# Transformer layer: retention, gated convolution and product-key expert feed-forward

A Trainium2 kernel in raw Bass, and a series of changes to it. Each change is traced through the code, then its result is given.

The kernel runs one layer over eight prompt tiles of 128 tokens and one 32-token `SAMPLE` tile: norm, projections, retention and short convolution, output projection, then 128 expert steps per prompt tile and 32 for the sample. A loop over `TOTAL` = 1056 steps drives the engines: ACT applies the activation and scales a row of `ring`, and the PE accumulates it into `expert_sum`. Most other work is written as generators that yield slot numbers, and `advance` issues each piece when the loop reaches its slot. Buffers such as `qkvg`, `x1`, `qT`, `conv_out` and the PSUM tensors `tp`, `mm` and `x1_ps` are shared by several stages. Order between engines comes only from semaphores, whose wait values are often computed by counting scheduled slots, as in `turns_before` and `scores_before`.

## The inputs

The reference program's inputs, by name, type and shape:

~~~text
x_prompt: float32 [1, 1024, 1024]
x_sample: float32 [1, 32, 1024]
state_ret: float32 [1, 1, 4, 128, 128]
state_conv: float32 [1, 1, 2, 512]
norm_mix_g: float32 [1, 1024]
w_in: float32 [1, 1024, 3584]
conv_w: float32 [1, 3, 512]
w_out: float32 [1, 1024, 1024]
norm_ffn_g: float32 [1, 1024]
peer_wq: float32 [1, 1024, 2048]
peer_keys1: float32 [1, 8, 128, 128]
peer_keys2: float32 [1, 8, 128, 128]
peer_u: float32 [1, 16384, 1024]
peer_v: float32 [1, 16384, 1024]
norm_final_g: float32 [1024]
~~~

## The kernel

This version passes the check below. Parts that the changes do not touch are left out, as marked.

~~~python
from contextlib import ExitStack
import concourse.bass as bass
from concourse import mybir
F32 = mybir.dt.float32
I32 = mybir.dt.int32
U32 = mybir.dt.uint32
ALU = mybir.AluOpType
ACT = mybir.ActivationFunctionType
AX_X = mybir.AxisListType.X
P = 128
D = 1024
KC = D // P
SEQ = 1024
DEC = 32
TOK = SEQ + DEC
TILES = SEQ // P
SAMPLE = TILES
H = 4
RET = H * P
CH = (D - RET) // P
PH = 8
BLK = 2 * PH
NK = 128
TOPK = 16
STEPS = PH * TOPK
QUADS = P // DEC
TOTAL = TILES * STEPS + STEPS // QUADS
RING = 7
BUFFERS = 3
UNIT = 256
RET_UNITS = 4 * RET // UNIT
CONV_UNITS = 3 * CH
EPS = 1e-6
LOWEST = -3.0e38
GROUPS = [(0, 1), (2, 3, 4), (5, 6, 7, SAMPLE)]
FIRST = -2 * STEPS
LAST = TOTAL + 16
FIRST_USE = [FIRST + 24, 47, 354]
RET_EVERY = [4, 3, 3]
CONV_EVERY = 4
MIX_AT = [FIRST + 60, 128, 460]
MIX_EVERY = 21
PASS_EVERY = 16
LATER = (4, 7, SAMPLE)
KEPT = RET // P
QUADS_AT = 7 * STEPS + 40
QUADS_IN = 0
def rows_of(t):
    return P if t < SAMPLE else DEC
def group_of(t):
    return [j for j, tiles in enumerate(GROUPS) if t in tiles][0]
def width(j):
    return sum(rows_of(t) for t in GROUPS[j])
def column(t):
    return P * (t - GROUPS[group_of(t)][0])
def place(t):
    return GROUPS[group_of(t)].index(t)
def first_use_at(j):
    return FIRST_USE[j]
def conv_at(j):
    return first_use_at(j) + RET_EVERY[j] * RET_UNITS * (1 if j == 0 else len(GROUPS[j]))
def mix_at(t):
    return 4 if t == 1 else MIX_AT[group_of(t)] + MIX_EVERY * place(t)
def out_at(t):
    j = group_of(t)
    after = mix_at(SAMPLE) + 22 + 10 * place(t) if j == 2 else mix_at(t) + 22
    return max(after, conv_at(j) + CONV_EVERY * CONV_UNITS + 2 + 10 * place(t))
def x_turn_at(t):
    if t < 2:
        return first_use_at(0) - 4 + 16 * t
    return {2: 37, 3: 45, 4: 49}.get(t, first_use_at(2) - 7 + 4 * place(t))
def x_root_at(t):
    return x_turn_at(t) - 3 if t < 2 else x_turn_at(GROUPS[group_of(t)][0]) - 3
def x1_root_at(t):
    return {2: mix_at(4) + 16, 3: out_at(4) + 10, 5: out_at(6) + 10, 7: out_at(SAMPLE) + 10}.get(t, out_at(t) + 10)
def end_of(t):
    return min((t + 1) * STEPS, TOTAL)
def sum_root_at(t):
    return {0: mix_at(2) + 16}.get(t, end_of(t) + 3)
def residual_stays(t):
    return t < 4
def sums_before_x1(t):
    return t - 2
def outs_before_back(t):
    return sum(out_at(u) <= end_of(t) for u in range(TILES + 1))
def sums_before_out(t):
    return sum(end_of(u) < out_at(t) for u in range(TILES + 1))
TURNS = [(x_turn_at(t), t, "x") for t in range(TILES + 1)]
TURNS += [(out_at(0) + 10, 0, "first"), (mix_at(1) + 23, 0, "xn"), (out_at(1) + 13, 1, "xn")]
for j in range(1, len(GROUPS)):
    TURNS += [(out_at(GROUPS[j][-1]) + 12 + 3 * place(t), t, "xn") for t in GROUPS[j]]
TURNS.sort()
def x_turn(t):
    return [x[1:] for x in TURNS].index((t, "x"))
def last_turn_at(j):
    return max(x[0] for x in TURNS if group_of(x[1]) == j and x[2] == "xn")
PASSES = [(0, 0, (0,), -130, 4, 0), (0, 1, (0,), -106, 4, 0), (0, 2, (0,), 12, 3, 1), (0, 3, (0,), 22, 2, 1)]
PASSES += [(0, h, (0, 1), 45 + 14 * (h - 4), 3, 0) for h in range(4, PH)]
PASSES += [(0, h, (1,), 98 + 7 * h, 3, 0) for h in range(4)]
for j in range(1, len(GROUPS)):
    PASSES += [(j, h, GROUPS[j], last_turn_at(j) + 5 + PASS_EVERY * h, 2, 0) for h in range(PH)]
SCORED = {(2, 3, 4): [(2, 0), (4, 2), (3, 7)], (5, 6, 7, SAMPLE): [(5, 0), (7, 2), (SAMPLE, 4), (6, 7)],
          (0, 1): [(0, 0), (1, 7)], (0,): [(0, 0)], (1,): [(1, 0)]}
SCORES = [(h, t) for _, h, tiles, *_ in PASSES for t, _ in SCORED[tiles]]
def score(h, t):
    return SCORES.index((h, t))
def pass_of(h, t):
    return [n for n, p in enumerate(PASSES) if p[1] == h and t in p[2]][0]
def pass_end(n):
    return PASSES[n][3] + -(-2 * KC // PASSES[n][4])
def copy_at(n):
    return pass_end(n) + (PASSES[n][4] == 2)
def keys_at(h, t):
    n = pass_of(h, t)
    return copy_at(n) + 1 + dict(SCORED[PASSES[n][2]])[t]
def scores_at(h, t):
    return keys_at(h, t) + (1 if PASSES[pass_of(h, t)][4] > 2 else 2)
def choose_at(h, t):
    if (h, t) == (1, 0):
        return 0
    if t == SAMPLE:
        return choose_at(PH - 1, t - 1) + 7 * (h + 1)
    return choose_at(PH - 1, t - 1) + 22 + 11 * h if t in LATER else scores_at(h, t) + 1
CHOICES = sorted(SCORES, key=lambda c: choose_at(*c))
PROMPT = [c for c in CHOICES[1:] if c[1] not in LATER]
def pick(h, t):
    return CHOICES.index((h, t))
def prompt(h, t):
    return PROMPT.index((h, t))
def passes_before(slot):
    return sum(p[3] < slot for p in PASSES)
def copies_before(slot):
    return sum(1 + (n == 0 or width(p[0]) > 2 * P) for n, p in enumerate(PASSES) if p[3] < slot)
def copied(n):
    return copies_before(PASSES[n][3] + 1)
def scores_before(slot):
    return sum(keys_at(h, t) < slot for h, t in SCORES)
def turns_before(slot):
    return sum(x[0] < slot for x in TURNS)
# ... lines 140 to 151 left out
USES = [uses_of(j) for j in range(len(GROUPS))]
USES_BEFORE = [sum(len(u) for u in USES[:j]) for j in range(len(GROUPS) + 1)]
def use_at(j, kind, unit, t=None):
    return [x[:3] for x in USES[j]].index((kind, unit, t))
def bank_index(j, q):
    return q % 3 if j == 0 and USES[0][q][3] < 0 else 0
def bank_before(j, q):
    return max((p for p in range(q) if bank_index(j, p) == bank_index(j, q)), default=None)
def taken_at(slot):
    kinds = [x[0] in ("ret", "C") for x in USES[0] if x[3] < slot]
    return sum(kinds), len(kinds) - sum(kinds)
def taken(j, q):
    flat = [x[0] for u in USES[:j] for x in u] + [x[0] for x in USES[j][:q + 1]]
    by_act = flat[-1] in ("ret", "C")
    return "act" if by_act else "dve", sum((k in ("ret", "C")) == by_act for k in flat)
def taken_all(j):
    flat = [x[0] for u in USES[:j + 1] for x in u]
    by_act = sum(k in ("ret", "C") for k in flat)
    return by_act, len(flat) - by_act
STREAM = sorted(
# ... lines 172 to 176 left out
ITEM = {x[2:]: i for i, x in enumerate(STREAM)}
# ... lines 178 to 187 left out
GATES = sorted(((t, first, last) for t in range(TILES + 1) for first, last in batches_of(t)),
               key=lambda b: pick(b[2], b[0]))
def gates_ready(t, h):
    return [n for n, b in enumerate(GATES) if b[0] == t and b[1] <= h <= b[2]][0] + 1
def layer_kernel(nc, xT, x, w_ret, w_conv, w_out, wq, keysT, uv, g_mix, g_ffn, g_fin, conv_par,
                 ret_state, cos_sin, decay_p, decay_s, edge_p, edge_s, block_decay, ident, sel, iota,
                 y, out_ret_p, out_ret_s, out_conv_p, out_conv_s):
    with ExitStack() as ctx:
        def sb(name, shape, dt=F32):
            return ctx.enter_context(nc.sbuf_tensor(name, shape, dt))
        def sem(name):
            return ctx.enter_context(nc.semaphore(name))
# ... lines 200 to 256 left out
        def xn_of_group(j):
            return xn_in[:, 0:KC * width(j)].rearrange("p (k c) -> p k c", k=KC)
        def xnT_of_group(j):
            at = xn_in if j else turn
            return at[:, 0:KC * width(j)].rearrange("p (k c) -> p k c", k=KC)
        def qk_of(t):
            return qkvg[:, t % 3, 0:2 * RET] if t < SAMPLE else x1[:, 2, :]
        def vg_of(t):
            return qkvg[:, t % 3, 2 * RET:] if t < SAMPLE else x1[:, 0, :]
        def squares_of(t):
            return vg_of(3) if t in GROUPS[1] else vg_of(t) if t < SAMPLE else vg_of(7)
        def k_dec_of(t):
            return qk_of(t)[:, 0:RET].rearrange("p (h c) -> p h c", h=H)
        def decayed_of(t):
            return qk_of(t)[:, RET:].rearrange("p (h c) -> p h c", h=H)
        def gatedT_of(t):
            return vg_of(t)[:, RET:].rearrange("p (h c) -> p h c", h=H) if t < SAMPLE else gatedT_s[:, :, :]
        def x1_of(t):
            return x1[:, t % 3, :] if t < SAMPLE else vg_of(5)
        def turned_of(t):
            return xn[:, t, :] if t < 2 else qk_of(t) if t < SAMPLE else vg_of(6)
        def scores_of(t, h):
            if t not in LATER:
                return scores[:, :, :]
            at = qkvg[:, 1, :] if t == SAMPLE else turn
            return at[:, h * 2 * NK:(h + 1) * 2 * NK].rearrange("p (s k) -> p s k", s=2)
        parked = [qkvg[:, 2, 0:D], qkvg[:, 2, D:], xn_in[:, KC * width(0):KC * width(0) + D], xn[:, 1, :]]
        def cs_of(t):
            return state_s[:, 0:2, :] if t == 1 else cs_sb[:, :, :]
        def x_hat_of(t):
            return qk_of(t)
        def x_of(t):
            return x1_of(t) if residual_stays(t) else qk_of(t)
        def residual_in(eng, t):
            eng.wait_ge(x_in[t], 16)
        def state_of(t):
            return state_p if t < SAMPLE else state_s
        expert_sum = ctx.enter_context(nc.psum_tensor("expert_sum", [P, D], F32))
        x1_ps = ctx.enter_context(nc.psum_tensor("x1_ps", [P, D], F32))
        tp = ctx.enter_context(nc.psum_tensor("tp", [P, 2, 512], F32))
        mm = ctx.enter_context(nc.psum_tensor("mm", [P, 2, 512], F32))
        def bank_of(j, q):
            b = bank_index(j, q)
            return expert_sum[:, (b - 1) * 512:b * 512] if b else mm[:, 1, :]
        def pass_width(n):
            return sum(rows_of(t) for t in PASSES[n][2])
        def query_bank(n, s):
            w = pass_width(n)
            if n == 0 and s:
                return x1_ps[:, 0:w]
            return mm[:, PASSES[n][5], s * 2 * P:s * 2 * P + w] if w <= 2 * P else mm[:, s, 0:w]
        def queryT(n, s):
            w = pass_width(n)
            if w <= 2 * P:
                return qT[:, s * 2 * P:s * 2 * P + w]
            return conv_tmp[:, 0, 0:w] if s else qT[:, 0:w]
        def xnT_of_first():
            return qk_of(0).rearrange("p (k c) -> p k c", k=KC)
# ... lines 315 to 327 left out
        last_table = sem("last_table")
        x_ahead_in = {t: sem(f"x_ahead_in{t}") for t in range(4, TILES + 1)}
        ret_in = [sem(f"ret_in{u}") for u in range(RING)]
        stream_in = [sem(f"stream_in{b}") for b in range(BUFFERS)]
        x_in = [sem(f"x_in{t}") for t in range(TILES + 1)]
        cs_in, cs_second_in = sem("cs_in"), sem("cs_second_in")
        state_in = sem("state_in")
        state_out = sem("state_out")
        tails_ready, tails_out = sem("tails_ready"), sem("tails_out")
        x_squared, x_rooted, x_scaled = sem("x_squared"), sem("x_rooted"), sem("x_scaled")
        projected, act_took, dve_took = sem("projected"), sem("act_took"), sem("dve_took")
        TAKEN = dict(act=act_took, dve=dve_took)
        silu_done, rotated, qkT_ready, qkT_copied = (sem("silu_done"), sem("rotated"), sem("qkT_ready"),
                                                     sem("qkT_copied"))
        scores_ready, decayed_ready, ret_ready = sem("scores_ready"), sem("decayed_ready"), sem("ret_ready")
        ret_squared, ret_rooted, gated = sem("ret_squared"), sem("ret_rooted"), sem("gated")
        tanh_done = sem("tanh_done")
        gatedT_ready, gatedT_copied = sem("gatedT_ready"), sem("gatedT_copied")
        wout_done, x1_ready, x1_squared, xn_ready = (sem("wout_done"), sem("x1_ready"), sem("x1_squared"),
# ... lines 347 to 362 left out
        CONSTS = [
            (edge_p_sb[:, :, :], edge_p), (decay_p_sb[:, :, :], decay_p), (iota_sb[:, :], iota),
            (edge_s_sb[:, :, :], edge_s), (decay_s_sb[:, :, :], decay_s),
        ]
        def wait(eng, s, value):
            if value > 0:
                eng.wait_ge(s, value)
        def advance(programs, slot):
            for p in programs:
                while p[1] <= slot:
                    p[1] = next(p[0], LAST + 1)
        def started(*generators):
            return [[g, FIRST - 1] for g in generators]
        def bc(ap, axis, n):
            ap = ap.unsqueeze(axis)
            shape = list(ap.shape)
            shape[axis] = n
            return ap.broadcast_to(shape)
        def x_loaded(eng, t):
            if residual_stays(t):
                residual_in(eng, t)
            else:
                eng.wait_ge(x_ahead_in[t], 16)
        def y_stored(eng, t):
            eng.wait_ge(y_out[t % 3], 16 * (t // 3 + 1))
        def tile_of(g):
            return g // STEPS, g % STEPS
        block = ctx.enter_context(nc.Block())
        @block.sync
        def _(sp):
            def load_first():
                yield FIRST
                sp.dma_start(x1[:, 0, :], x[0:P, :]).then_inc(x_in[0], 16)
                for u in range(RING):
                    sp.dma_start(ring[:, u, :], w_ret[u]).then_inc(ret_in[u], 16)
                    if u == 1:
                        sp.dma_start(x1[:, 1, :], x[P:2 * P, :]).then_inc(x_in[1], 16)
                    if u == 3:
                        sp.dma_start(cs_sb[:, :, :], cos_sin[0:P, :, :]).then_inc(cs_in, 16)
                        for dst, src in CONSTS:
                            sp.dma_start(dst, src).then_inc(consts_in, 16)
                        sp.dma_start(par[:, :, :], conv_par).then_inc(par_in, 16)
            def load_x_ahead(t):
                n, j = rows_of(t), group_of(t)
                yield mix_at(1) + 20 if t == 4 else first_use_at(j) - 22
                if residual_stays(t):
                    wait(sp, sum_started, sums_before_x1(t))
                    sp.dma_start(x1_of(t), x[t * P:(t + 1) * P, :]).then_inc(x_in[t], 16)
                    return
                if t == 4:
                    sp.wait_ge(gated, 2)
                else:
                    sp.wait_ge(x1_ready, GROUPS[j][0])
                    sp.wait_ge(xnT_copied, 2 * turns_before(first_use_at(j) - 22))
                if t == SAMPLE:
                    sp.wait_ge(sum_started, 3)
                    sp.wait_ge(xn_placed, 1)
                sp.dma_start(x_of(t)[0:n, :], x[t * P:t * P + n, :]).then_inc(x_ahead_in[t], 16)
            def used(i):
                kind, j, n = STREAM[i][2:]
                if kind == "wq":
                    return pass_end(j) - 1, queried, 2 * (j + 1)
# ... lines 425 to 457 left out
                sp.dma_start(keys_sb[:, :, :], keysT).then_inc(keys_in, 16)
                sp.dma_start(cs_of(1), cos_sin[P:2 * P, :, :]).then_inc(cs_second_in, 16)
                sp.dma_start(g_fin_sb[:, :], g_fin).then_inc(g_fin_in, 16)
                yield STEPS
                sp.wait_ge(rotated, 2)
                sp.dma_start(state_s[:, :, :], ret_state).then_inc(state_in, 16)
            def load_x(t):
                n = rows_of(t)
                rows = slice(t * P, t * P + n)
                if residual_stays(t):
                    return
                if t == SAMPLE:
                    yield out_at(5) + KC + 2
                    sp.wait_ge(wout_done, 5 + 2)
                elif t in (4, 7):
                    yield end_of(t - 4) + 2
                    sp.wait_ge(sum_started, sums_before_x1(t))
                    wait(sp, xn_placed, t - 4)
                else:
                    yield mix_at(SAMPLE) + 20
                    sp.wait_ge(gated, SAMPLE + 1)
                sp.dma_start(x1_of(t)[0:n, :], x[rows, :]).then_inc(x_in[t], 16)
            def load_cs(t):
                if t < 2:
                    return
                n, r = rows_of(t), place(t)
                yield mix_at(t) - (16 if r else 10)
# ... lines 485 to 491 left out
            def store_states():
# ... lines 493 to 497 left out
                yield mix_at(SAMPLE) + 20
                sp.wait_ge(gated, TILES + 1)
                sp.dma_start(out_ret_p, state_p[:, :, :]).then_inc(state_out, 16)
                sp.dma_start(out_ret_s, state_s[:, :, :]).then_inc(state_out, 16)
# ... lines 502 to 530 left out
        def _(act):
            act.dma_start(ident_sb[:, :], ident).then_inc(ident_in, 16)
            act.dma_start(g_mix_sb[:, :], g_mix).then_inc(g_mix_in, 16)
            act.wait_ge(eps_set, 1)
            act.activation(stat[:, 8:9], eps_sb[:, :], ACT.Sqrt).then_inc(root_table, 1)
            def norm(t):
                n, r = rows_of(t), t
                root = 10 + place(t)
                yield x_root_at(t) - (0 if t < 2 else 3 - place(t))
                x_loaded(act, t)
                wait(act, x1_ready, (0, 1, GROUPS[2][0])[group_of(t)])
                if r == 0:
                    act.wait_ge(root_table, 1)
                else:
                    wait(act, x_scaled, 2 * GROUPS[group_of(t)][0])
                act.activation(squares_of(t)[0:n, :], x_of(t)[0:n, :], ACT.Square,
                               accum_out=stat[0:n, root:root + 1]).then_inc(x_squared, 1)
                yield x_root_at(t)
                act.wait_ge(x_squared, r + 1)
                act.activation(stat[0:n, root:root + 1], stat[0:n, root:root + 1], ACT.Sqrt, bias=eps_sb[0:n, :],
                               scale=1.0 / D).then_inc(x_rooted, 1)
            def projection(j):
                for q, (kind, unit, t, slot) in enumerate(USES[j]):
                    if kind not in ("ret", "C"):
                        continue
                    yield slot if slot in range(4) else slot + (RET_EVERY[j] if kind == "ret" else CONV_EVERY)
                    act.wait_ge(projected, USES_BEFORE[j] + q + 1)
                    bank = bank_of(j, q)
                    if kind == "C":
                        if unit:
                            act.wait_ge(dve_took, taken(j, q - 1)[1])
                        elif j > 1:
                            act.wait_ge(keyed, scores_before(slot) - 1)
                        act.activation(gate_c[:, 0:width(j)], bank[:, 0:width(j)], ACT.Copy).then_inc(act_took, 1)
                        continue
                    n, at = rows_of(t), (unit % 4) * UNIT
                    if unit in (0, 4):
                        wait(act, x1_ready, GROUPS[j][0])
                        if t == SAMPLE and unit:
                            act.wait_ge(sum_started, 4)
                            act.wait_ge(xn_placed, 2)
                    dst = qk_of(t) if unit < 4 else vg_of(t)
                    act.activation(dst[0:n, at:at + UNIT], bank[0:n, 0:UNIT], ACT.Copy).then_inc(act_took, 1)
            def retention(t):
                n, r, j = rows_of(t), t, group_of(t)
# ... lines 576 to 578 left out
                if scores_before(at):
                    act.wait_ge(first_keyed, 2)
                    wait(act, keyed, scores_before(at) - 1)
                act.activation(qT[0:n, :], vg_of(t)[0:n, RET:], ACT.Tanh, scale=0.5).then_inc(tanh_done, 1)
                yield at + 5
                for i in range(2):
                    act.wait_ge(qkT_ready, 2 * r + i + 1)
                    act.activation(qkT[:, i * H:(i + 1) * H, 0:n],
                                   tp[:, i, :].rearrange("p (h c) -> p h c", h=H)[:, :, 0:n],
                                   ACT.Copy).then_inc(qkT_copied, 1)
                yield at + 16
                act.wait_ge(ret_squared, r + 1)
# ... lines 591 to 594 left out
                act.activation(gatedT_of(t)[:, :, 0:n], mm[:, 0, :].rearrange("p (h c) -> p h c", h=H)[:, :, 0:n],
                               ACT.Copy).then_inc(gatedT_copied, 1)
            def out(t):
                n, r, j = rows_of(t), t, group_of(t)
                at = out_at(t)
                yield at + 10
                if r == 0:
# ... lines 602 to 606 left out
                    act.activation(stat[:, 7:8], stat[:, 6:7], ACT.Identity, bias=eps_sb[:, :],
                                   scale=1.0 / D).then_inc(first_squared, 1)
                    act.wait_ge(x1_ready, 1)
                    act.activation(turned_of(t)[:, half:], x1_of(t)[:, half:], ACT.Square,
                                   accum_out=stat[:, 4:5]).then_inc(x1_squared, 1)
# ... lines 612 to 615 left out
                    return
                act.wait_ge(x1_ready, r + 1)
                root = 14 + t
                act.activation(turned_of(t)[0:n, :], x1_of(t)[0:n, :], ACT.Square,
# ... lines 620 to 624 left out
            def turn_round(c):
                slot, t, of = TURNS[c]
                n = rows_of(t)
                if of == "x":
                    return
                if of == "xn":
                    dst = xnT_of_group(group_of(t))[:, :, column(t):column(t) + n]
                else:
                    dst = xnT_of_first()
                for i in range(2):
                    yield slot + 2 + i
                    act.wait_ge(xnT_ready, 2 * c + i + 1)
                    act.activation(dst[:, i * 4:(i + 1) * 4, :],
                                   tp[:, i, :].rearrange("p (h c) -> p h c", h=4)[:, :, 0:n],
                                   ACT.Copy).then_inc(xnT_copied, 1)
            def queries():
                for m, (j, h, tiles, *_) in enumerate(PASSES):
                    yield copy_at(m)
                    act.wait_ge(silu_done, sum(mix_at(t) < copy_at(m) for t in range(TILES + 1)))
                    w = pass_width(m)
                    if m == 0:
                        for s in range(2):
                            act.wait_ge(queried, s + 1)
                            act.activation(queryT(m, s), query_bank(m, s), ACT.Copy).then_inc(query_copied, 1)
                        continue
                    act.wait_ge(queried, 2 * (m + 1))
                    act.wait_ge(first_keyed, 2)
                    wait(act, keyed, score(h, tiles[0]) - 1)
                    if w <= 2 * P:
                        act.activation(qT[:, :].rearrange("p (s c) -> p s c", s=2)[:, :, 0:w],
                                       mm[:, PASSES[m][5], :].rearrange("p (s c) -> p s c", s=2)[:, :, 0:w],
                                       ACT.Copy).then_inc(query_copied, 1)
                    else:
                        for s in range(2):
                            act.activation(queryT(m, s), query_bank(m, s), ACT.Copy).then_inc(query_copied, 1)
            def score_copies():
                for c, (h, t) in enumerate(SCORES):
                    if c == 0:
                        continue
                    n = rows_of(t)
                    yield scores_at(h, t)
                    act.wait_ge(keyed, c)
                    if t not in LATER:
                        wait(act, scores_read, prompt(h, t))
                    act.activation(scores_of(t, h)[0:n, :, :], tp[0:n, c % 2, 0:2 * NK].rearrange("p (s k) -> p s k", s=2),
                                   ACT.Copy).then_inc(keyed_copied, 1)
            def exponentials():
                for t, first, last in GATES:
                    n = rows_of(t)
                    yield choose_at(last, t) + 6
                    act.wait_ge(exp_in, pick(last, t) + 1)
                    g = gate[0:n, t % 5, first * TOPK:(last + 1) * TOPK]
                    act.activation(g, g, ACT.Exp).then_inc(exp_done, 1)
            def quads():
                yield QUADS_AT
                y_stored(act, 6)
                act.wait_ge(xn_ready, SAMPLE + 1)
                for q in range(QUADS):
                    act.activation(xn[q * DEC:(q + 1) * DEC, SAMPLE % 2, :], turned_of(SAMPLE)[0:DEC, :],
                                   ACT.Copy).then_inc(quads_xn, 1)
            def finish(t):
                n = rows_of(t)
                yield end_of(t)
                if t == SAMPLE:
# ... lines 689 to 697 left out
                    return
                act.wait_ge(slot_free, end_of(t))
                act.activation(sum_T[t][:, :, :], expert_sum[:, :].rearrange("p (k t) -> p k t", k=KC),
                               ACT.Copy).then_inc(sum_copied, 1)
                yield end_of(t) + 3
                act.wait_ge(sum_back, t + 1)
                act.activation(xn[0:n, t % 2, :], x1_ps[0:n, :], ACT.Square,
                               accum_out=stat[0:n, 6:7]).then_inc(sum_squared, 1)
                yield sum_root_at(t)
                act.wait_ge(sum_squared, 2 * t + 1)
                act.activation(stat[0:n, 6:7], stat[0:n, 6:7], ACT.Sqrt, bias=eps_sb[0:n, :],
                               scale=1.0 / D).then_inc(sum_squared, 1)
            programs = started(*[finish(t) for t in range(TILES + 1)],
                               *[norm(t) for t in range(TILES + 1)], *[projection(j) for j in range(len(GROUPS))],
                               *[stage(t) for t in range(TILES + 1) for stage in (retention, out)],
                               *[turn_round(c) for c in range(len(TURNS))],
                               queries(), score_copies(), exponentials(), quads())
            for slot in range(FIRST, 0):
                advance(programs, slot)
            for g in range(TOTAL):
                act.wait_ge(dotted, g + 1)
                d = dots[:, g % RING:g % RING + 1]
                act.activation(d, d, ACT.Gelu_apprx_tanh).then_inc(gelu_done, 1)
                t, k = tile_of(g)
                if t == SAMPLE:
                    if k == 0:
# ... lines 724 to 731 left out
                v = ring[:, g % RING, D:2 * D]
                act.activation(v, v, ACT.Copy, scale=w).then_inc(scaled, 1)
                advance(programs, g)
            for slot in range(TOTAL, LAST + 1):
                advance(programs, slot)
        @block.tensor
        def _(pe):
# ... lines 739 to 747 left out
            def projection(j):
                xnj = xn_of_group(j)
                w = width(j)
                for q, (kind, unit, t, slot) in enumerate(USES[j]):
                    yield slot
                    before = bank_before(j, q)
                    if before is not None:
                        who, count = taken(j, before)
                        pe.wait_ge(TAKEN[who], count)
                    elif j:
                        by_act, by_dve = taken_all(j - 1)
                        pe.wait_ge(act_took, by_act)
                        pe.wait_ge(dve_took, by_dve)
                        pe.wait_ge(query_copied, copied(max(m for m, p in enumerate(PASSES) if p[3] < first_use_at(j)
                                                            and (p[5] == 1 or pass_width(m) > 2 * P))))
                    bank = bank_of(j, q)
                    if kind == "ret":
                        if t == GROUPS[j][0] or j == 0:
                            weight = item_in("ret", j, unit, t).rearrange("p (k n) -> p k n", k=KC)
                        n, at = rows_of(t), column(t)
                        for k in range(KC):
                            yield slot if slot in range(4) else slot + k // 3
                            if k in (0, KC // 2):
                                pe.wait_ge(xnT_copied, 2 * x_turn(t) + 1 + k // (KC // 2))
                            ins = pe.matmul(bank[0:n, 0:UNIT], xnj[:, k, at:at + n], weight[:, k, :],
                                            start=(k == 0), stop=(k == KC - 1))
                    else:
                        if unit == 0:
                            pe.wait_ge(xnT_copied, 2 * x_turn(GROUPS[j][-1]) + 2)
                        if unit % 2 == 0:
                            item = item_in("conv", j, unit // 2).rearrange("p (u k n) -> p u k n", u=2, k=KC)
                        for k in range(KC):
                            yield slot + k // 3
                            ins = pe.matmul(bank[:, 0:w], item[:, unit % 2, k, :], xnj[:, k, :],
                                            start=(k == 0), stop=(k == KC - 1))
                    ins.then_inc(projected, 1)
            def retention(t):
# ... lines 785 to 789 left out
                scores_left_tp(scores_before(at))
                wait(pe, xnT_copied, 2 * turns_before(at))
                pe.wait_ge(rotated, r + 1)
                for i in range(2):
# ... lines 794 to 797 left out
                pe.wait_ge(qkT_copied, 2 * r + 2)
                wait(pe, query_copied, copies_before(at))
                for h in range(H):
                    ins = pe.matmul(mm[0:n, 0, h * P:h * P + n], qkT[:, H + h, 0:n], qkT[:, h, 0:n],
# ... lines 802 to 814 left out
                yield at + 18
                pe.wait_ge(gated, r + 1)
                for h in range(H):
                    ins = pe.transpose(mm[:, 0, h * P:h * P + n], ret_o[0:n, h, :], ident_sb[0:n, 0:n])
# ... lines 819 to 825 left out
            def out(t):
                n, r, j = rows_of(t), t, group_of(t)
                at = out_at(t)
                for k in range(KC):
                    yield at + k
                    if k == 0:
                        pe.wait_ge(gatedT_copied, r + 1)
                        pe.wait_ge(dve_took, taken_all(j)[1])
                        wait(pe, x1_ready, r)
                        wait(pe, y_ready, sums_before_out(t))
                    lhsT = gatedT_of(t)[:, k, 0:n] if k < H else conv_out[:, k - H, column(t):column(t) + n]
                    for i in range(2):
# ... lines 838 to 851 left out
            def turn_round(c):
                slot, t, of = TURNS[c]
                n = rows_of(t)
                src = x_hat_of(t) if of == "x" else turned_of(t)
                yield slot
                if c == 0:
                    pe.wait_ge(ident_in, 16)
                if of == "xn":
                    pe.wait_ge(xn_ready, t + 1)
                wait(pe, xnT_copied, 2 * c)
                scores_left_tp(scores_before(slot))
                retained = [t0 for t0 in range(TILES + 1) if mix_at(t0) + 15 <= slot]
                if retained:
                    pe.wait_ge(ret_squared, max(retained) + 1)
                for i in range(2):
                    yield slot + i
                    if of == "x":
                        pe.wait_ge(x_scaled, 2 * t + i + 1)
                    if of == "first":
                        pe.wait_ge(xn_ready if i else xn_half, 1)
                    for k in range(4 * i, 4 * i + 4):
                        ins = pe.transpose(tp[:, i, k % 4 * P:k % 4 * P + n], src[0:n, k * P:(k + 1) * P],
                                           ident_sb[0:n, 0:n])
                    ins.then_inc(xnT_ready, 1)
            def queries():
                for m, (j, h, tiles, slot, pace, _) in enumerate(PASSES):
                    yield slot
                    pe.wait_ge(xnT_copied, 2 * turns_before(slot))
                    if m == 0:
                        pe.wait_ge(keys_in, 16)
                    else:
                        pe.wait_ge(query_copied, copied(m - 1))
                    if j == 0:
                        by_act, by_dve = taken_at(slot)
                        pe.wait_ge(act_took, by_act)
                        pe.wait_ge(dve_took, by_dve)
                    if pass_width(m) > 2 * P:
                        by_act, by_dve = taken_all(j)
                        pe.wait_ge(act_took, by_act)
                        pe.wait_ge(dve_took, by_dve)
                    weight = item_in("wq", m, h).rearrange("p (b k n) -> p b k n", b=2, k=KC)
                    for s in range(2):
                        for k in range(KC):
                            yield slot + (KC * s + k) // pace
                            ins = pe.matmul(query_bank(m, s), weight[:, s, k, :], xnT_of_pass(m)[:, k, :],
                                            start=(k == 0), stop=(k == KC - 1))
                        ins.then_inc(queried, 1)
            def scores_left_tp(n):
                if n:
                    pe.wait_ge(first_read, 2)
                wait(pe, keyed_copied, n - 1)
# ... lines 903 to 930 left out
            def back(t):
                n = rows_of(t)
                yield end_of(t) + 1
                if t < SAMPLE:
                    pe.wait_ge(sum_copied, t + 1)
                pe.wait_ge(x1_ready, outs_before_back(t))
                wait(pe, y_ready, t)
                total_T = sum_T[t] if t < SAMPLE else folded_T
                for c in range(KC):
# ... lines 940 to 950 left out
            for g in range(TOTAL):
                advance(programs, g)
                t, k = tile_of(g)
                if k == 0:
                    n = rows_of(t)
                    pe.wait_ge(xn_ready, t + 1)
                    if t == 0:
                        by_act, by_dve = taken_at(0)
                        pe.wait_ge(act_took, by_act)
                        pe.wait_ge(dve_took, by_dve)
                    wait(pe, sum_copied, t)
                    for c in range(KC):
                        ins = pe.matmul(expert_sum[:, c * P:c * P + n], x1_of(t)[0:n, c * P:(c + 1) * P],
                                        ident_sb[0:n, 0:n], is_transpose=True, start=(c % 4 == 0), stop=False,
                                        skip_group_check=True)
                    ins.then_inc(sum_started, 1)
                pe.wait_ge(scaled, g + 1)
                for c in range(KC):
# ... lines 969 to 975 left out
        def _(dve):
            done = [0]
            def op(ins):
                ins.then_inc(dve_op, 1)
                done[0] += 1
            def settle():
                dve.wait_ge(dve_op, done[0])
# ... lines 983 to 985 left out
            def norm(t):
                n, r, j, c = rows_of(t), t, group_of(t), x_turn(t)
                yield x_turn_at(t) - 1
                dve.wait_ge(x_rooted, r + 1)
                op(dve.reciprocal(stat[0:n, 9:10], stat[0:n, 10 + place(t):11 + place(t)]))
                settle()
                for i in range(2):
                    cols = slice(i * D // 2, (i + 1) * D // 2)
                    dve.tensor_scalar(x_hat_of(t)[0:n, cols], x_of(t)[0:n, cols], stat[0:n, 9:10], None,
                                      ALU.mult).then_inc(x_scaled, 1)
                for i in range(2):
                    yield x_turn_at(t) + 2 + i
                    if r == 0 and i == 0:
                        dve.wait_ge(g_mix_in, 16)
                    wait(dve, projected, USES_BEFORE[j])
                    if j > 1:
                        dve.wait_ge(queried, 2 * passes_before(first_use_at(j)))
                    dve.wait_ge(xnT_ready, 2 * c + i + 1)
                    dve.tensor_tensor(xn_of_group(j)[:, i * 4:(i + 1) * 4, column(t):column(t) + n],
                                      tp[:, i, :].rearrange("p (h c) -> p h c", h=4)[:, :, 0:n],
                                      bc(g_mix_sb[:, i * 4:(i + 1) * 4], 2, n), ALU.mult).then_inc(xnT_copied, 1)
            def conv(j):
# ... lines 1008 to 1011 left out
                for c in range(CH):
# ... lines 1013 to 1038 left out
                        settle()
                    last = j == len(GROUPS) - 1
                    ins = dve.tensor_copy(new_tail[:, c, 0, :], taps[:, prompt:prompt + 2])
                    if sample:
                        ins.then_inc(tails_ready, 1)
                        dve.tensor_copy(new_tail[:, c, 1, :], taps[:, length:length + 2]).then_inc(tails_ready, 1)
                    else:
                        op(ins)
                    yield USES[j][qb][3] + 4
                    dve.wait_ge(projected, USES_BEFORE[j] + qb + 1)
                    for a, b, shift in pieces:
                        ins = dve.tensor_tensor(conv_out[:, c, a:b], bank_of(j, qb)[:, a:b],
                                                conv_y[:, a + shift:b + shift], ALU.mult)
                        if b < w:
                            op(ins)
                    ins.then_inc(dve_took, 1)
            def retention(t):
                n, r, j = rows_of(t), t, group_of(t)
                at = mix_at(t)
# ... lines 1058 to 1071 left out
                dve.wait_ge(act_took, taken(j, use_at(j, "ret", 3, t))[1])
                wait(dve, queried, 2 * passes_before(at))
                wait(dve, gatedT_ready, r)
                settle()
                op(dve.tensor_tensor(rot[0:n], qk, bc(cs[0:n, 0, :], 1, 2 * H), ALU.mult))
# ... lines 1077 to 1118 left out
                dve.scalar_tensor_tensor(o, o, 0.5, g.rearrange("p (h c) -> p h c", h=H),
                                         ALU.mult, ALU.mult).then_inc(gated, 1)
            def out(t):
                n, r, j = rows_of(t), t, group_of(t)
                at = out_at(t)
                yield at + 9
                if r == 0:
                    x1t = x1_of(t)
                    for i in range(2):
                        cols = slice(i * D // 2, (i + 1) * D // 2)
                        dve.wait_ge(wout_done, i + 1)
                        dve.tensor_tensor(x1t[:, cols], x1t[:, cols], x1_ps[:, cols],
                                          ALU.add).then_inc(x1_ready if i else x1_half, 1)
                    yield at + 11
                    dve.wait_ge(x1_squared, 2)
# ... lines 1134 to 1143 left out
                x1t = x1_of(t)[0:n, :]
                dve.tensor_tensor(x1t, x1t, x1_ps[0:n, :], ALU.add).then_inc(x1_ready, 1)
                yield x1_root_at(t) + 1
                dve.wait_ge(x1_squared, 2 * r + 2)
# ... lines 1148 to 1152 left out
            def place_xn(t):
# ... lines 1154 to 1156 left out
                dve.scalar_tensor_tensor(xn[:, t % 2, :], x1_of(t), stat[:, root:root + 1], g_ffn_sb[:, :],
                                         ALU.mult, ALU.mult).then_inc(xn_placed, 1)
            def best16(values, indices, s, rest, read=None):
                op(dve.max(values[:, 0:8], s))
# ... lines 1161 to 1267 left out
            def quads():
                yield QUADS_AT
                steps = STEPS // QUADS
                dve.wait_ge(chosen, PH * (TILES + 1))
                dve.wait_ge(gate_ready, len(GATES))
                for q in range(QUADS):
                    rows, cols = slice(q * DEC, (q + 1) * DEC), slice(q * steps, (q + 1) * steps)
                    dve.tensor_copy(idx[rows, QUADS_IN, 0:steps], idx[0:DEC, SAMPLE % 5, cols]).then_inc(quads_idx, 1)
                    dve.tensor_copy(gate[rows, QUADS_IN, 0:steps], gate[0:DEC, SAMPLE % 5, cols]).then_inc(quads_gate, 1)
# ... lines 1277 to 1315 left out
_OUTS = [("y", (TOK, D)), ("ret_p", (P, H, P)), ("ret_s", (P, H, P)), ("conv_p", (P, CH, 2)), ("conv_s", (P, CH, 2))]
def constants():
# ... lines 1318 to 1336 left out
    sel = np.tile(np.eye(DEC, dtype=f), (QUADS, 1))
    iota = np.tile(np.arange(TOPK, dtype=f), (P, 1))
    return dict(cos_sin=cos_sin, decay_p=dp, decay_s=ds, edge_p=ep, edge_s=es, ident=eye, sel=sel, iota=iota), (cp, cs)
def kernel(x_prompt, x_sample, state_ret, state_conv, norm_mix_g, w_in, conv_w, w_out, norm_ffn_g, peer_wq,
# ... lines 1341 to 1352 left out
    def by_channel(v):
        return v.reshape(-1, CH, P).transpose(2, 1, 0)
# ... lines 1355 to 1370 left out
    for name, v in data.items():
        v = np.ascontiguousarray(v)
        arrays[f"in_{name}"] = v
        aps[name] = nc.dram_tensor(f"in_{name}", v.shape, mybir.dt.from_np(v.dtype), kind="ExternalInput").ap()
    outs = [nc.dram_tensor(f"out_{n}", s, F32, kind="ExternalOutput").ap() for n, s in _OUTS]
# ... lines 1376 to 1379 left out
    def ret(v):
        return v.transpose(1, 0, 2)[None, None]
    def conv(v):
        return v.transpose(2, 1, 0).reshape(1, 1, 2, CH * P)
# ... lines 1384 to 1386 left out
~~~

## The check

Each version is built for the chip and then run in the instruction-level simulator with its race detector on. The run must end, and the outputs must be finite and agree with the reference within bounds. A version can fail by a data race (a PSUM bank conflict among them), a semaphore race, a deadlock, NaN or inf, wrong values, a read of memory that it has not written, or a refusal by the build. The simulator fills memory that was never written with NaN and refuses most reads of bytes that still belong to an earlier tile.

## Change 1, to the kernel above

This one passes the check and is taken as given; some later changes start from it.

~~~diff
--- before.py
+++ after.py
@@ -35,10 +35,10 @@
 GROUPS = [(0, 1), (2, 3, 4), (5, 6, 7, SAMPLE)]
 FIRST = -2 * STEPS
 LAST = TOTAL + 16
-FIRST_USE = [FIRST + 24, 47, 354]
+FIRST_USE = [FIRST + 24, 44, 348]
 RET_EVERY = [4, 3, 3]
 CONV_EVERY = 4
-MIX_AT = [FIRST + 60, 128, 460]
+MIX_AT = [FIRST + 60, 126, 446]
 MIX_EVERY = 21
 PASS_EVERY = 16
 LATER = (4, 7, SAMPLE)
@@ -68,9 +68,9 @@
 def x_turn_at(t):
     if t < 2:
         return first_use_at(0) - 4 + 16 * t
-    return {2: 37, 3: 45, 4: 49}.get(t, first_use_at(2) - 7 + 4 * place(t))
+    return first_use_at(group_of(t)) - 7 + 4 * place(t)
 def x_root_at(t):
-    return x_turn_at(t) - 3 if t < 2 else x_turn_at(GROUPS[group_of(t)][0]) - 3
+    return x_turn_at(t) - 3 if t < 2 else first_use_at(group_of(t)) - 10
 def x1_root_at(t):
     return {2: mix_at(4) + 16, 3: out_at(4) + 10, 5: out_at(6) + 10, 7: out_at(SAMPLE) + 10}.get(t, out_at(t) + 10)
 def end_of(t):
@@ -95,8 +95,8 @@
 def last_turn_at(j):
     return max(x[0] for x in TURNS if group_of(x[1]) == j and x[2] == "xn")
 PASSES = [(0, 0, (0,), -130, 4, 0), (0, 1, (0,), -106, 4, 0), (0, 2, (0,), 12, 3, 1), (0, 3, (0,), 22, 2, 1)]
-PASSES += [(0, h, (0, 1), 45 + 14 * (h - 4), 3, 0) for h in range(4, PH)]
-PASSES += [(0, h, (1,), 98 + 7 * h, 3, 0) for h in range(4)]
+PASSES += [(0, h, (0, 1), 43 + 14 * (h - 4), 3, 0) for h in range(4, PH)]
+PASSES += [(0, h, (1,), 96 + 7 * h, 3, 0) for h in range(4)]
 for j in range(1, len(GROUPS)):
     PASSES += [(j, h, GROUPS[j], last_turn_at(j) + 5 + PASS_EVERY * h, 2, 0) for h in range(PH)]
 SCORED = {(2, 3, 4): [(2, 0), (4, 2), (3, 7)], (5, 6, 7, SAMPLE): [(5, 0), (7, 2), (SAMPLE, 4), (6, 7)],
@@ -120,7 +120,7 @@
         return 0
     if t == SAMPLE:
         return choose_at(PH - 1, t - 1) + 7 * (h + 1)
-    return choose_at(PH - 1, t - 1) + 22 + 11 * h if t in LATER else scores_at(h, t) + 1
+    return choose_at(PH - 1, t - 1) + 7 + 12 * h if t in LATER else scores_at(h, t) + 1
 CHOICES = sorted(SCORES, key=lambda c: choose_at(*c))
 PROMPT = [c for c in CHOICES[1:] if c[1] not in LATER]
 def pick(h, t):
~~~

## Change 2, to the kernel above

This one passes the check and is taken as given; a later change starts from it.

~~~diff
--- before.py
+++ after.py
@@ -68,9 +68,9 @@
 def x_turn_at(t):
     if t < 2:
         return first_use_at(0) - 4 + 16 * t
-    return {2: 37, 3: 45, 4: 49}.get(t, first_use_at(2) - 7 + 4 * place(t))
+    return first_use_at(group_of(t)) - 7 + 4 * place(t)
 def x_root_at(t):
-    return x_turn_at(t) - 3 if t < 2 else x_turn_at(GROUPS[group_of(t)][0]) - 3
+    return x_turn_at(t) - 3 if t < 2 else first_use_at(group_of(t)) - (1 if waits_aside(t) else 10)
 def x1_root_at(t):
     return {2: mix_at(4) + 16, 3: out_at(4) + 10, 5: out_at(6) + 10, 7: out_at(SAMPLE) + 10}.get(t, out_at(t) + 10)
 def end_of(t):
@@ -79,6 +79,10 @@
     return {0: mix_at(2) + 16}.get(t, end_of(t) + 3)
 def residual_stays(t):
     return t < 4
+def waits_aside(t):
+    return t == 4
+def aside_until(t):
+    return STEPS * (t - 3) + 1
 def sums_before_x1(t):
     return t - 2
 def outs_before_back(t):
~~~

## Change 3, on top of change 1

~~~diff
--- before.py
+++ after.py
@@ -70,7 +70,7 @@
         return first_use_at(0) - 4 + 16 * t
     return first_use_at(group_of(t)) - 7 + 4 * place(t)
 def x_root_at(t):
-    return x_turn_at(t) - 3 if t < 2 else first_use_at(group_of(t)) - 10
+    return x_turn_at(t) - 3 if t < 2 else first_use_at(group_of(t)) - (1 if waits_aside(t) else 10)
 def x1_root_at(t):
     return {2: mix_at(4) + 16, 3: out_at(4) + 10, 5: out_at(6) + 10, 7: out_at(SAMPLE) + 10}.get(t, out_at(t) + 10)
 def end_of(t):
@@ -79,6 +79,10 @@
     return {0: mix_at(2) + 16}.get(t, end_of(t) + 3)
 def residual_stays(t):
     return t < 4
+def waits_aside(t):
+    return t == 4
+def aside_until(t):
+    return STEPS * (t - 3) + 1
 def sums_before_x1(t):
     return t - 2
 def outs_before_back(t):
@@ -264,7 +268,7 @@
         def vg_of(t):
             return qkvg[:, t % 3, 2 * RET:] if t < SAMPLE else x1[:, 0, :]
         def squares_of(t):
-            return vg_of(3) if t in GROUPS[1] else vg_of(t) if t < SAMPLE else vg_of(7)
+            return vg_of(3) if t in (2, 3) else vg_of(t) if t < SAMPLE else vg_of(7)
         def k_dec_of(t):
             return qk_of(t)[:, 0:RET].rearrange("p (h c) -> p h c", h=H)
         def decayed_of(t):
@@ -286,9 +290,14 @@
         def x_hat_of(t):
             return qk_of(t)
         def x_of(t):
+            if waits_aside(t):
+                return conv_out[:, :, :].rearrange("p c n -> p (c n)")[:, 0:D]
             return x1_of(t) if residual_stays(t) else qk_of(t)
         def residual_in(eng, t):
-            eng.wait_ge(x_in[t], 16)
+            if waits_aside(t):
+                eng.wait_ge(x_moved, 1)
+            else:
+                eng.wait_ge(x_in[t], 16)
         def state_of(t):
             return state_p if t < SAMPLE else state_s
         expert_sum = ctx.enter_context(nc.psum_tensor("expert_sum", [P, D], F32))
@@ -334,7 +343,7 @@
         state_in = sem("state_in")
         state_out = sem("state_out")
         tails_ready, tails_out = sem("tails_ready"), sem("tails_out")
-        x_squared, x_rooted, x_scaled = sem("x_squared"), sem("x_rooted"), sem("x_scaled")
+        x_squared, x_rooted, x_scaled, x_moved = sem("x_squared"), sem("x_rooted"), sem("x_scaled"), sem("x_moved")
         projected, act_took, dve_took = sem("projected"), sem("act_took"), sem("dve_took")
         TAKEN = dict(act=act_took, dve=dve_took)
         silu_done, rotated, qkT_ready, qkT_copied = (sem("silu_done"), sem("rotated"), sem("qkT_ready"),
@@ -404,15 +413,13 @@
                         sp.dma_start(par[:, :, :], conv_par).then_inc(par_in, 16)
             def load_x_ahead(t):
                 n, j = rows_of(t), group_of(t)
-                yield mix_at(1) + 20 if t == 4 else first_use_at(j) - 22
+                yield out_at(1) + 10 if waits_aside(t) else first_use_at(j) - 22
                 if residual_stays(t):
                     wait(sp, sum_started, sums_before_x1(t))
                     sp.dma_start(x1_of(t), x[t * P:(t + 1) * P, :]).then_inc(x_in[t], 16)
                     return
-                if t == 4:
-                    sp.wait_ge(gated, 2)
-                else:
-                    sp.wait_ge(x1_ready, GROUPS[j][0])
+                sp.wait_ge(x1_ready, GROUPS[j][0])
+                if t > 4:
                     sp.wait_ge(xnT_copied, 2 * turns_before(first_use_at(j) - 22))
                 if t == SAMPLE:
                     sp.wait_ge(sum_started, 3)
@@ -464,15 +471,15 @@
             def load_x(t):
                 n = rows_of(t)
                 rows = slice(t * P, t * P + n)
-                if residual_stays(t):
+                if residual_stays(t) or waits_aside(t):
                     return
                 if t == SAMPLE:
                     yield out_at(5) + KC + 2
                     sp.wait_ge(wout_done, 5 + 2)
-                elif t in (4, 7):
-                    yield end_of(t - 4) + 2
+                elif t == 7:
+                    yield end_of(3) + 2
                     sp.wait_ge(sum_started, sums_before_x1(t))
-                    wait(sp, xn_placed, t - 4)
+                    sp.wait_ge(xn_placed, 3)
                 else:
                     yield mix_at(SAMPLE) + 20
                     sp.wait_ge(gated, SAMPLE + 1)
@@ -538,7 +545,7 @@
                 root = 10 + place(t)
                 yield x_root_at(t) - (0 if t < 2 else 3 - place(t))
                 x_loaded(act, t)
-                wait(act, x1_ready, (0, 1, GROUPS[2][0])[group_of(t)])
+                wait(act, x1_ready, 1 if t in (2, 3) else GROUPS[group_of(t)][0])
                 if r == 0:
                     act.wait_ge(root_table, 1)
                 else:
@@ -637,6 +644,11 @@
                     act.activation(dst[:, i * 4:(i + 1) * 4, :],
                                    tp[:, i, :].rearrange("p (h c) -> p h c", h=4)[:, :, 0:n],
                                    ACT.Copy).then_inc(xnT_copied, 1)
+            def move_x(t):
+                yield aside_until(t)
+                act.wait_ge(sum_started, sums_before_x1(t))
+                act.wait_ge(x_scaled, 2 * t + 2)
+                act.activation(x1_of(t), x_of(t), ACT.Copy).then_inc(x_moved, 1)
             def queries():
                 for m, (j, h, tiles, *_) in enumerate(PASSES):
                     yield copy_at(m)
@@ -711,7 +723,7 @@
                                *[norm(t) for t in range(TILES + 1)], *[projection(j) for j in range(len(GROUPS))],
                                *[stage(t) for t in range(TILES + 1) for stage in (retention, out)],
                                *[turn_round(c) for c in range(len(TURNS))],
-                               queries(), score_copies(), exponentials(), quads())
+                               move_x(4), queries(), score_copies(), exponentials(), quads())
             for slot in range(FIRST, 0):
                 advance(programs, slot)
             for g in range(TOTAL):
@@ -1045,6 +1057,8 @@
                     else:
                         op(ins)
                     yield USES[j][qb][3] + 4
+                    if c == 0:
+                        wait(dve, x_moved, min(j, 1))
                     dve.wait_ge(projected, USES_BEFORE[j] + qb + 1)
                     for a, b, shift in pieces:
                         ins = dve.tensor_tensor(conv_out[:, c, a:b], bank_of(j, qb)[:, a:b],
~~~

The change parks tile 4's `x` in `conv_out`, loads and roots it later, and has ACT copy it to `x1` in `move_x`. Two things are to be checked: whether tile 4's load, square and root complete in time for its turn without touching data of tile 1, and whether ACT can reach `move_x` while the DVE's `conv(1)` waits for `x_moved`.

The load enters `conv_out` at slot 26 + 10 = 36 behind `x1_ready` ≥ 2, so `out(1)` has read both `conv_out` and `gatedT_of(1)`. Tile 4's square, at slot 42, writes `vg_of(4)`, the same bytes as `vg_of(1)`, behind the same count. Its root is at 43, one slot before the DVE's `norm(4)`. This place holds.

`move_x(4)` yields `aside_until(4)` = 129, so ACT issues it behind `act.wait_ge(dotted, g + 1)`, a count of 130. It also needs `sum_started` ≥ 2, which the PE raises in step 128 after `advance(programs, 128)`. Group 1's convolution units start at `conv_at(1)` = 44 + 72 = 116, four slots apart: channel 0 has 116, 120 and 124, and the DVE's product into `conv_out` falls on 124 + 4 = 128. There it waits for `x_moved` ≥ 1, a slot before ACT may raise it. The PE's next unit, at slot 128, takes the same bank and waits for that product's `dve_took`, so the second `sum_started` does not come. The DVE waits for ACT, ACT for step 129's `dotted` from the DVE, and the PE, whose `sum_started` would be needed next, for the DVE: a deadlock.

Verdict: it deadlocks.

Result: the version deadlocked.

~~~text
DeadlockException: Deadlock detected!
simulate(): machine quiescent with 20 timeline(s) still parked — deadlock:
  Core 0: DVE waits for ACT, ACT waits for DVE.
  Core 0: DVE is stuck at I-25897 (EventSemaphore, just before kernel.py:1064): x_moved (Sem152) is 0 and must be >= 1. ACT I-5676 (Activation, kernel.py:651) would add 1, but comes 4 instructions after I-5669, where ACT is stuck.
  Core 0: ACT is stuck at I-5669 (Activation, kernel.py:732): dotted (Sem197) is 129 and must be >= 130. DVE I-31145 (ISA, kernel.py:1325) would add 1, but comes 7 instructions after I-25897, where DVE is stuck; 926 more instructions would add to it.
[cut]
~~~

## Change 4, on top of change 1

~~~diff
--- before.py
+++ after.py
@@ -70,7 +70,7 @@
         return first_use_at(0) - 4 + 16 * t
     return first_use_at(group_of(t)) - 7 + 4 * place(t)
 def x_root_at(t):
-    return x_turn_at(t) - 3 if t < 2 else first_use_at(group_of(t)) - 10
+    return x_turn_at(t) - 3 if t < 2 else first_use_at(group_of(t)) - (1 if waits_aside(t) else 10)
 def x1_root_at(t):
     return {2: mix_at(4) + 16, 3: out_at(4) + 10, 5: out_at(6) + 10, 7: out_at(SAMPLE) + 10}.get(t, out_at(t) + 10)
 def end_of(t):
@@ -79,6 +79,10 @@
     return {0: mix_at(2) + 16}.get(t, end_of(t) + 3)
 def residual_stays(t):
     return t < 4
+def waits_aside(t):
+    return t == 4
+def aside_until(t):
+    return STEPS * (t - 3) + 1
 def sums_before_x1(t):
     return t - 2
 def outs_before_back(t):
~~~

The change moves tile 4's square and root nine slots later and adds two helpers of which only `waits_aside` is called. Two things are to be checked: whether ACT can raise `x_rooted` for tile 4 without work that the DVE's waiting `norm(4)` holds back, and whether `vg_of(3)` is still free as scratch when tile 4's square writes it.

Tile 4's `x_root_at` is 44 - 1 = 43, so ACT squares it at slot 42 and takes the root at 43. The DVE's `norm(4)` waits for `x_rooted` ≥ 5 at 45 - 1 = 44. The square needs `x_ahead_in[4]`, requested at slot 24 behind `gated` ≥ 2, and `x1_ready` ≥ 1 and `x_scaled` ≥ 4 from group 0; the root needs `x_squared` ≥ 5. Of ACT's other work on the way, tile 1's square at 36 and the copies of its turn at 41 and 42 rest on DVE slots 35 to 40, and step 43 itself needs the DVE's dots through step 43. All of this lies ahead of slot 44, so `x_rooted` arrives.

`vg_of(3)` is `qkvg[:, 0, 2 * RET:]`, formerly `vg_of(0)`. Its last reader was `out(0)` through `gatedT_of(0)`, finished once `x1_ready` is 1. Tiles 2 and 3 write the same scratch at 31 and 32 on ACT, and ACT waits for `x_squared` ≥ 4 at 34, before tile 4's square. Tile 3's own values come with unit 4, at 44 + 39 = 83, copied by ACT at 86. At slot 42 the scratch holds nothing that is still needed.

Verdict: it passes the check.

Result: the version passed the check.

## Change 5, to the kernel above

~~~diff
--- before.py
+++ after.py
@@ -35,10 +35,10 @@
 GROUPS = [(0, 1), (2, 3, 4), (5, 6, 7, SAMPLE)]
 FIRST = -2 * STEPS
 LAST = TOTAL + 16
-FIRST_USE = [FIRST + 24, 47, 354]
+FIRST_USE = [FIRST + 24, 44, 348]
 RET_EVERY = [4, 3, 3]
 CONV_EVERY = 4
-MIX_AT = [FIRST + 60, 128, 460]
+MIX_AT = [FIRST + 60, 126, 446]
 MIX_EVERY = 21
 PASS_EVERY = 16
 LATER = (4, 7, SAMPLE)
~~~

The change starts the projections and mixing of groups 1 and 2 earlier, leaving tiles 2 to 4's `x` turns and the first group's queries at their slots. Two things are to be checked: whether tile 4's `xnT_copied` can arrive while the PE waits for it in `projection(1)`, and whether `scores_before(mix_at(2))` counts every key product that reads `qT` before `retention(2)` overwrites it.

Tile 4's `x` turn stays at 49, entry 7 of `TURNS`, and the PE issues its halves in slots 49 and 50. Group 1's first use is 44 and its tiles follow three slots apart, so tile 4's first unit is at 50: k = 0 waits there for `xnT_copied` ≥ 15, and k = 4 for 16 in slot 51. The DVE's two products need `xnT_ready` 15 and 16, and `projected` ≥ 28, which is group 0's units. Each half is transposed before the PE waits for its copy, so both counts arrive.

`mix_at(2)` is now 126. Head 3's pass for tile 1 starts at 98 + 21 = 119 and is copied at 125, so `keys_at(3, 1)` = 126. `scores_before` tests `keys_at(h, t) < slot`; it gives 15 and leaves this sixteenth product, score 15, out. ACT's `retention(2)` therefore waits for `keyed` ≥ 14 and writes the tanh over all of `qT`. Score 15 is a PE product into `tp[:, 1]` whose query still lies in `qT`, and a count of 14 says nothing about it. ACT's write to `qT` races with the PE's read.

Verdict: it fails with a data race.

Result: the version failed with a data race.

~~~text
RaceCondition: Single-core race (core 0)
WRITE(qT) without proper synchronization with prior op READ(qT) which is PE instruction #1837, but this WRITE is only synchronized with PE instructions through #1815.
Prior Instruction I-14207 :  PE Matmult wait:S[ret_squared]>=2 out=[dt.float32@tp_set+512:[[1024, 128], [1, 128]]] in=[dt.float32@keys_sb_set+768:[[2048, 128], [1, 128]], dt.float32@qT_set:[[512, 128], [1, 128]]] start_tensor_calc=True stop_tensor_calc=True tile_size=(128, 128) tile_position=(0, 0) 
Current Instruction I-5651 : ACT Activation wait:S[keyed]>=14 out=[dt.float32@qT_set:[[512, 128], [1, 512]]] in=[dt.float32@qkvg_set+5632:[[6144, 128], [1, 512]], 0, 0.5, 0] func=ActivationFunctionType.Tanh  update:S[tanh_done]++1
~~~

## Change 6, on top of change 2

~~~diff
--- before.py
+++ after.py
@@ -408,15 +408,13 @@
                         sp.dma_start(par[:, :, :], conv_par).then_inc(par_in, 16)
             def load_x_ahead(t):
                 n, j = rows_of(t), group_of(t)
-                yield mix_at(1) + 20 if t == 4 else first_use_at(j) - 22
+                yield out_at(1) + 10 if waits_aside(t) else first_use_at(j) - 22
                 if residual_stays(t):
                     wait(sp, sum_started, sums_before_x1(t))
                     sp.dma_start(x1_of(t), x[t * P:(t + 1) * P, :]).then_inc(x_in[t], 16)
                     return
-                if t == 4:
-                    sp.wait_ge(gated, 2)
-                else:
-                    sp.wait_ge(x1_ready, GROUPS[j][0])
+                sp.wait_ge(x1_ready, GROUPS[j][0])
+                if t > 4:
                     sp.wait_ge(xnT_copied, 2 * turns_before(first_use_at(j) - 22))
                 if t == SAMPLE:
                     sp.wait_ge(sum_started, 3)
~~~

The change issues tile 4's early load of `x` at `out_at(1) + 10` and makes it wait for `x1_ready` instead of `gated`. Two things are to be checked: whether `qk_of(4)` has no reader or writer left from tile 1 when the load lands, and whether the SP's wait for `x1_ready` holds back no load that `out(1)` needs to raise it.

`qk_of(4)` is `qkvg[:, 1, 0:2 * RET]`, the bytes of `qk_of(1)`. Retention of tile 1 ends with `gated` = 2. The PE's transposes of `ret_o` wait for that, ACT's copy into `gatedT_of(1)` follows them, and `out(1)` waits at k = 0 for `gatedT_copied` ≥ 2. The DVE's add in `out(1)` raises `x1_ready` to 2, so the new wait implies the old one. `out(1)` itself reads `gatedT_of(1)`, which lies in `vg_of(1)`. The next users are tile 4's: ACT's square at slot 45 behind `x_ahead_in[4]` ≥ 16, the DVE's scaling at 47, the PE's transposes at 48 and 49, and ACT's first projection copy at 47 + 6 + 3 = 56. The buffer is free when the load lands.

The SP's wait is at slot 26 + 10 = 36. `out(1)` multiplies in slots 26 to 33 and adds at 35, so nothing it reads has a later slot. `x1_of(1)` was loaded by `load_first`, and the loads of tiles 2 and 3 stand at 47 - 22 = 25, ahead of the wait. The remaining waits of `out(1)`, `gatedT_copied`, `dve_took` and `x1_ready` ≥ 1, are raised by ACT and the DVE. The SP is released after slot 35, before ACT's use.

Verdict: it passes the check.

Result: the version passed the check.
